# A change to a kernel

A Trainium2 kernel in raw Bass. Each change is traced through the code before it is run; then its result is given, and at the end why.

## The inputs

From the reference program:

~~~python
D_MODEL = 1024
BATCH = 1
SEQ = 256
DEPTH = 2
EPS = 1e-6
D_FF = -(-8 * D_MODEL // (3 * 256)) * 256
POOL_WINDOWS = (2, 4, 8, 16)
POOL_WIDTH = D_MODEL // 2
POOL_GROUP = POOL_WIDTH // len(POOL_WINDOWS)
HGRN_HEADS = 4
HGRN_DK = 128
HGRN_DV = (D_MODEL // 2) // HGRN_HEADS
HGRN_CHUNK = 64
HGRN_KW = HGRN_HEADS * HGRN_DK
HGRN_VW = HGRN_HEADS * HGRN_DV
HYB_IN = POOL_WIDTH + 2 * HGRN_KW + 2 * HGRN_VW
HYB_OUT = POOL_WIDTH + HGRN_VW
DIL_GROUPS = ((128, 1), (512, 4), (2048, 16))
ATT_HEADS_PER_GROUP = 8
ATT_HEAD_DIM = 64
ATT_GROUP_WIDTH = ATT_HEADS_PER_GROUP * ATT_HEAD_DIM
N_ATT_HEADS = len(DIL_GROUPS) * ATT_HEADS_PER_GROUP
ATT_QKV = 3 * len(DIL_GROUPS) * ATT_GROUP_WIDTH
ATT_OUT = ATT_GROUP_WIDTH
REL_BUCKETS = 32
REL_MAX_DIST = 2048
N_HYB = (DEPTH + 1) // 2
N_ATT = DEPTH // 2
HEAD_DIM = 128
BLOCK = 128
GRID_W = 64
NEG_INF = -1e30
RET_HEADS = D_MODEL // 256
RET_DK = 128
RET_DV = 256
RET_CHUNK = 128
RET_THETA = 10000.0
SWA_KV_HEADS = 2
def setup_inputs(seed=0):
    out = dict(first_inputs(seed))
    for name, value in second_inputs(seed + 1).items():
        if name != "x":
            out[name + "_2"] = value
    return out
def setup_inputs(seed=0):
    import zlib
    import numpy as np
    out = dict(_drawn_inputs(seed))
    spreads = {}
    factors = {'ret_norm_2': 4.264,
     'swa_q_norm_2': 8.0,
     'swa_k_norm_2': 8.0,
     'swa_sink_2': 8.0,
     'ax_q_norm_2': 8.0,
     'ax_k_norm_2': 8.0}
    for name, (base, spread) in spreads.items():
        noise = np.random.default_rng([zlib.crc32(name.encode()), seed]).standard_normal(out[name].shape)
        drawn = base * np.exp(spread * noise) if base else spread * noise
        out[name] = __import__('jax').numpy.asarray(drawn.astype(out[name].dtype))
    for name, factor in factors.items():
        out[name] = (out[name] * factor).astype(out[name].dtype)
    return out
~~~

## The kernel

This version passes the check below. Parts that the changes do not touch are left out, as marked.

~~~python
from contextlib import ExitStack
import concourse.bass as bass
from concourse import mybir
F32 = mybir.dt.float32
F32R = mybir.dt.float32r
ALU = mybir.AluOpType
ACT = mybir.ActivationFunctionType
AX = mybir.AxisListType.X
P = 128
S = 256
D = 1024
KD = D // P
# ... lines 13 to 18 left out
RAW = 6
HALF = 1024
# ... lines 21 to 24 left out
DIL_SCALE = DE ** -0.5
# ... lines 26 to 29 left out
FIRST, _n = {}, 0
ADA_FIRST = 8
EARLY = 3
for _name, _k in PHASES:
    FIRST[_name] = _n
# ... lines 35 to 62 left out
def program(nc, t):
    with ExitStack() as ctx:
        s = {name: ctx.enter_context(nc.semaphore(name)) for name in SEMS}
        raw_in = [s[f"raw_in{i}"] for i in range(RAW)]
# ... lines 67 to 70 left out
        ps = ctx.enter_context(nc.psum_tensor("ps", [P, 8, 512], F32))
        raw = sb(ctx, "raw", [P, RAW, 2 * HALF])
# ... lines 73 to 76 left out
        hhi = sb(ctx, "hhi", [P, KD, S], F32R)
        hlo = sb(ctx, "hlo", [P, KD, S], F32R)
        cols = sb(ctx, "cols", [P, NCOLS])
        ident = sb(ctx, "ident", [P, P])
        ones = sb(ctx, "ones", [P, P])
        scol = sb(ctx, "scol", [P, 8, KD])
        shcol = sb(ctx, "shcol", [P, 8, KD])
        sc = sb(ctx, "sc", [P, KD])
        stat = sb(ctx, "stat", [P, 16])
        small = sb(ctx, "small", [P, 6, 16])
        with ExitStack() as first:
            ada_ring = sb(first, "ada_ring", [P, 2, 4, 512])
            acc_a = sb(first, "acc_a", [P, 6 * 512])
            gg = sb(first, "gg", [P, 2, D])
            grow = sb(first, "grow", [P, D])
            with ExitStack() as r:
                xn1 = sb(r, "xn1", [P, 2, D])
# ... lines 94 to 104 left out
            with ExitStack() as r:
                f1 = sb(r, "f1", [P, 12, S])
                tok1 = sb(r, "tok1", [P, 2, 1024])
# ... lines 108 to 153 left out
        def flat(bank, n=2):
            return ps[:, bank:bank + n, :].rearrange("p a b -> p (a b)")
        def col(name, i=0, n=1):
            return cols[:, COLS[name] + i:COLS[name] + i + n]
        def bcast(ap, n):
            return ap.unsqueeze(1).to_broadcast([ap.shape[0], n, ap.shape[1]])
        def row_of(ap, n):
            return bass.AP(ap.tensor, ap.offset, [[0, P], [1, n]])
        SWA_CHUNKS = [24 * S] + [16 * S + 512 * i for i in range(4)]
# ... lines 163 to 168 stand in the diff
        def free_for(b):
            return b - 1 if b > 14 else b - 2
        SWA_SSQ_BANK = (0, 0, 1, 2, 2)
        def y_ready(eng, p, i):
            if i < 3:
                eng.wait_ge(s["y_bank"], 3 * p + i + 1)
            else:
                eng.wait_ge(s["pe_used"], Y_DONE[p])
# ... lines 177 to 179 left out
        def turned_ps(j, k):
            banks = TURN_BANKS[j]
            second = banks[k] in banks[:k]
            return ps[:, banks[k], second * S:(second + 1) * S]
        def bank_last(j, k):
            return max(i for i in range(KD) if TURN_BANKS[j][i] == TURN_BANKS[j][k])
        def h32_slot(j, k):
            return xn_of(j)[1][:, (k // 2) % 2, (k % 2) * S:(k % 2 + 1) * S]
# ... lines 188 to 192 left out
        def next_halves(j):
            H0 = Y_DONE[j - 1]
            return H0 + 2, H0 + 3
# ... lines 196 to 205 stand in the diff
        def dl_tile1(hd):
            return flat(3 + 3 * hd)[:, 0:768]
        def dl_tile0(hd):
# ... lines 209 to 232 left out
        def src_cols(w, col0, kh):
            return w[kh * 512:(kh + 1) * 512, bass.ds(col0, 512)].rearrange("(k p) n -> p k n", p=P), 4
# ... lines 235 to 240 left out
        HYB = [("A", 0, 0), ("B", 1024, 4), ("B", 512, 0), ("A", 1536, 512), ("B", 2048, 8)]
        QKV_B = [("B", 0, 0), ("B", 512, 4), ("B", 1024, 8)]
        QKV_A = [("A", 3072, 0), ("A", 3584, 512), ("A", 4096, 1024)]
        EVEN = [("M", 4096, (24, 1024)), ("B", 3072, 16), ("B", 3584, 20), ("A", 1024, 0), ("A", 1536, 512),
                ("B", 0, 0), ("B", 512, 4), ("B", 2048, 8), ("B", 2560, 12)]
        ODD = [("M", 1024, (8, 0)), ("B", 0, 0), ("B", 512, 4)]
# ... lines 247 to 261 stand in the diff
                for b, (_, col0, _) in enumerate(blocks):
                    for kh in range(2):
                        load(n + 2 * b + kh, it, src_cols(w, col0 + step * it, kh))
            def swiglu(n, layer):
                wi, wo = ffn_in[layer], ffn_out[layer]
                load(n, 0, src_up(wi, 0))
                load(n + 1, 0, src_up(wi, FF))
                with sp.Fori(0, (NG1 - 1) // 2) as i:
# ... lines 270 to 274 left out
            def mlp(n, layer, iters):
                wi, wo = up2[layer], down2[layer]
                load(n, 0, src_up(wi, 0))
                with sp.Fori(0, iters) as i:
                    for j in range(3):
                        load(n + 1 + 2 * j, i, src_up(wi, (3 * i + j + 1) * GW))
                        load(n + 2 + 2 * j, i, src_down(wo, (3 * i + j) * GW))
                for g in range(3 * iters, NG2):
# ... lines 283 to 293 stand in the diff
            proj(FIRST["qkv"], t["att_w_qkv"][0], QKV_A)
            with sp.Fori(0, 2) as i:
                proj(FIRST["qkv"] + 6, t["att_w_qkv"][0], QKV_B, i, 1536)
            for c in range(2):
                load(FIRST["att_out"] + c, 0, src_down(t["att_w_out"][0], c * 2 * P))
            swiglu(FIRST["ffn1"], 1)
            proj(FIRST["even_in"], t["w_in_even_2"][0], EVEN)
# ... lines 301 to 307 left out
            for i in range(4):
                tt, c = i // 2, slice((i % 2) * 512, (i % 2 + 1) * 512)
                sp.wait_ge(s["x_ready"], 4 * 7 + i + 1)
                sp.dma_start(t["out"][0, tt * P:(tt + 1) * P, c], x[:, tt, c]).then_inc(s["out_done"], 16)
            sp.wait_ge(s["out_done"], 64)
        @block.gpsimd
        def _(pool):
            def ada_blocks(first, blocks):
                for i, (j, n) in enumerate(blocks):
                    b = first + i
                    for kh in range(2):
                        if b:
                            pool.wait_ge(s["ada_step"], 8 * (b - 1) + 4 * (kh + 1))
                        src, _ = src_cols(t["ada_w"][j // 2, j % 2], n, kh)
# ... lines 322 to 325 left out
            def gain_row(j):
                if j:
                    pool.wait_ge(s["gates_ready"], j)
                pool.dma_start(grow[:, :], row_of(t["norm_post"][j // 2, j % 2], D)).then_inc(s["grow_in"], 16)
            pool.memset(att1[:, :, :], 0.0).then_inc(s["att_zero"], 1)
            SHIFT_SCALE, GATE = [0, 512, 1024, 1536], [2048, 2560]
            pool.wait_ge(s["ada_used"], ADA_FIRST)
# ... lines 333 to 348 left out
            pool.wait_ge(s["hlo_ready"], 8 * 3)
# ... lines 350 to 356 left out
            pool.wait_ge(s["hlo_ready"], 8 * 5)
# ... lines 358 to 367 left out
            pool.wait_ge(s["hlo_ready"], 8 * 7)
# ... lines 369 to 371 left out
        def _(act):
            A = nc.scalar
            def split(H, it=0):
                if isinstance(it, int) and H >= HALVES:
                    return
                n, h = H // 2, H % 2
                if h == 0:
                    act.wait_ge(raw_in[slot(n)], in_count(n) + 16 * it)
                if H >= 4:
                    act.wait_ge(s["pe_used"], H - 3 + 12 * it)
                A.copy(whi[:, H % 4, :], raw[:, slot(n), h * HALF:(h + 1) * HALF]).then_inc(s["hi_ready"], 1)
            def evac(b, done, kind, dst, f, tok, it=0, per=0):
                act.wait_ge(s["pe_used"], done + 12 * it)
                pair = pair_of(b)
                if kind == "B":
                    out = f[:, bass.ds(dst + per * it, 4), :].rearrange("p a b -> p (a b)")
                    A.copy(out, flat(pair)).then_inc(s["proj_free"], 1)
                elif kind == "A":
                    A.copy(tok[:, :, dst:dst + 512], ps[:, pair:pair + 2, :]).then_inc(s["proj_free"], 1)
                else:
                    A.copy(f[:, dst[0]:dst[0] + 2, :].rearrange("p a b -> p (a b)"), ps[:, pair, :])
                    A.copy(tok[:, :, dst[1]:dst[1] + 256], ps[:, pair + 1, :].rearrange("p (a b) -> p a b", a=2)) \
                        .then_inc(s["proj_free"], 1)
            def proj(name, blocks, f, tok, at=0, it=0, per=0, last=None):
                for b, (kind, _, dst) in enumerate(blocks):
                    for q in range(4):
                        if b == last and q == 3:
                            evac(BLOCK0[name] + at + b, 2 * FIRST[name] + 4 * (at + b + 1), kind, dst, f, tok, it, per)
                        split(2 * (FIRST[name] + 2 * (at + b)) + 4 + q, it)
                    if b != last:
                        evac(BLOCK0[name] + at + b, 2 * FIRST[name] + 4 * (at + b + 1), kind, dst, f, tok, it, per)
# ... lines 403 to 405 left out
            def rsqrt(dst, src, scale, sem_ln, n_ln, sem_r):
                A.activation(dst, src, ACT.Ln, bias=eps[:, 0:1], scale=scale).then_inc(sem_ln, 1)
                act.wait_ge(sem_ln, n_ln)
                A.activation(dst, dst, ACT.Exp, scale=-0.5).then_inc(sem_r, 1)
# ... lines 410 to 419 left out
            def square_x(j, i):
                c = slice((i % 2) * 512, (i % 2 + 1) * 512)
                act.wait_ge(s["x_ready"], 4 * (j - 1) + i + 1) if j else act.wait_ge(s["x_in"], 16)
                A.activation(xn_of(j)[0][:, i // 2, c], x[:, i // 2, c], ACT.Square,
                             accum_out=stat[:, 4 + i:5 + i]).then_inc(s["ssq_x"], 1)
            def root(dst, half, total, sem_mean, n, sem_root):
                act.wait_ge(s[sem_mean], n)
                small_n[0] += 1
                A.activation(dst, half, ACT.Ln, bias=total, scale=1.0 / D).then_inc(s["act_step"], 1)
                act.wait_ge(s["act_step"], small_n[0])
                A.activation(dst, dst, ACT.Exp, scale=-0.5).then_inc(s[sem_root], 1)
# ... lines 431 to 434 left out
            def root_x(j, tt):
                act.wait_ge(s["ssq_x"], 4 * j + 2 * tt + 2)
                root(small[:, 5, 3 + tt:4 + tt], stat[:, 5 + 2 * tt:6 + 2 * tt], small[:, 5, 7 + tt:8 + tt],
                     "mean_x", 2 * j + tt + 1, "root_x")
            def norms(j):
                if j in (1, 2, 3, 4):
                    square_y(j - 1, 0)
                    square_y(j - 1, 1)
                    root_y(j - 1, 0)
                    square_y(j - 1, 2)
                    square_x(j, 0)
                    square_y(j - 1, 3)
                    root_y(j - 1, 1)
                else:
                    square_x(j, 0)
                square_x(j, 1)
                root_x(j, 0)
# ... lines 452 to 476 stand in the diff
                H0, G = 2 * n, NG1 * call
                def body(g, it=0, before=range(2), after=range(2, 6)):
                    early = isinstance(it, int) and g < 2
# ... lines 480 to 486 left out
                    A.copy(hidhi1[:, g % 2, :], hid1[:, g % 2, :]).then_inc(s["hhid_hi"], 1)
# ... lines 488 to 526 left out
            act.dma_start(vtab[:, :], t["vtab"]).then_inc(s["const_in"], 16)
            act.dma_start(voh[:, :], t["voh"]).then_inc(s["const_in"], 16)
            act.wait_ge(s["cols_in"], 16)
# ... lines 530 to 535 stand in the diff
                             scale=1.0 / DIL_SCALE).then_inc(s["vec_dil_c"], 1)
            act.wait_ge(s["vec_dil"], 4)
            A.copy(vrow[:, 3 * VLEN_DIL:], ps[0:8, 7, :]).then_inc(s["vec_dil_c"], 1)
            act.wait_ge(s["vec_dil_c"], 4)
# ... lines 540 to 562 stand in the diff
                                 scale=-1.0).then_inc(s["sig_ready"], 1)
                    act.wait_ge(s["sig_ready"], 1)
                    A.activation(fl[:, 1024:2048], fl[:, 1024:2048], ACT.Sigmoid).then_inc(s["sig_ready"], 1)
                    tables(SILU)
                    act.wait_ge(s["pool_d"], 1)
                    A.copy(pooled[:, :, :].rearrange("p a b -> p (a b)"), flat(6)).then_inc(s["pool_dc"], 1)
                    act.wait_ge(s["lb_done"], 1)
                    act.wait_ge(s["sig_ready"], 2)
                    for h in range(HL):
                        a = h * S
                        A.activation(bandqk[:, 1024 + a:1024 + a + S], sq1[:, h, :], ACT.Copy,
                                     scale=small[:, 4, 4 + h:5 + h])
                        ins = A.activation(fl[:, 1024 + a:1024 + a + S], fl[:, 1024 + a:1024 + a + S], ACT.Identity,
                                           bias=small[:, 4, h:h + 1], scale=small[:, 4, 4 + h:5 + h])
                    ins.then_inc(s["hg_prep"], 1)
            act.wait_ge(s["proj_free"], 3)
            A.activation(fl[:, 0:1024], fl[:, 0:1024], ACT.Silu).then_inc(s["sig_ready"], 1)
            act.wait_ge(s["pool_y"], 1)
            for g in range(4):
                A.activation(y1[:, g, :], ps[:, 6 + g // 2, (g % 2) * S:(g % 2 + 1) * S], ACT.Copy,
                             scale=col("pool_scale", g)).then_inc(s["pool_yc"], 1)
            def level_copies(lv):
# ... lines 585 to 591 left out
                A.copy(kn[:, :, 1, :], k4[:, :, 1, :]).then_inc(s["hg_copied"], 1)
# ... lines 593 to 616 left out
            A.copy(att1o[:, :, :].rearrange("p a b -> p (a b)"), ps[:, 2, :]).then_inc(s["hg_merged"], 1)
            act.wait_ge(s["proj_free"], 5)
# ... lines 619 to 642 left out
            def dl_exp(p, hd, tt):
                a, n, k = (0, 768, 4 * p + 2 * hd) if tt else (768, 384, 4 * p + 2 * hd + 1)
                act.wait_ge(s["dl_z"], k + 1)
                A.activation(prob2[:, p % 2, hd, a:a + n], prob2[:, p % 2, hd, a:a + n], ACT.Exp, scale=-1.0,
                             bias=small[:, 0, k:k + 1], accum_out=small[:, 1, k:k + 1]).then_inc(s["dl_e"], 1)
            def dl_copy(p, i):
                j0, j1 = dl_unit(i)
                act.wait_ge(s["dl_t"], 5 * p + i + 1)
                A.copy(pt2[:, j0 * P:j1 * P], dl_turned(p, i)).then_inc(s["dl_tc"], 1)
# ... lines 652 to 695 left out
            def sw_exp(h):
# ... lines 697 to 701 left out
                A.activation(small[:, 3, 2 * h:2 * h + 2], small[:, 0, 2 * h:2 * h + 2], ACT.Exp,
                             bias=sinkt[:, h:h + 1]).then_inc(s["sw_sink"], 1)
# ... lines 704 to 865 left out
            def ax_exp(h):
# ... lines 867 to 869 left out
                for u in range(2):
                    A.activation(prob3[:, h % 3, u * S:(u + 1) * S], ps[:, h % 2, u * S:(u + 1) * S], ACT.Exp,
                                 bias=small[:, 0, 2 * h + u:2 * h + u + 1],
                                 accum_out=small[:, 1, 2 * h + u:2 * h + u + 1]).then_inc(s["ax_e"], 1)
            def ax_copy(h):
# ... lines 875 to 877 left out
                A.copy(pt4[:, h % 2, :], ps[:, 2, :]).then_inc(s["ax_tc"], 1)
            def ax_yhi(i):
                act.wait_ge(s["ax_o"], 2 * i + 2)
                A.copy(y3[i], ps[:, 3, :]).then_inc(s["ax_hi"], 1)
# ... lines 882 to 940 left out
        def _(dve):
            V = nc.vector
            steps = [0]
            def link(ins):
                steps[0] += 1
                ins.then_inc(s["dve_step"], 1)
                dve.wait_ge(s["dve_step"], steps[0])
            def split(H, it=0):
                if isinstance(it, int) and H >= HALVES:
                    return
                n, h = H // 2, H % 2
                dve.wait_ge(s["hi_ready"], H + 1 + 12 * it)
                V.tensor_tensor(wlo[:, H % 4, :], raw[:, slot(n), h * HALF:(h + 1) * HALF],
                                whi[:, H % 4, :].bitcast(F32), ALU.subtract).then_inc(s["lo_ready"], 1)
            def ada_item(acc, b, n, k, it=0):
                kh, kk = k // 4, k % 4
# ... lines 957 to 959 left out
                if k == 0:
                    ins = V.tensor_scalar(out, ada_ring[:, kh, kk, :], sc[:, k:k + 1], None, ALU.mult)
                else:
                    dve.wait_ge(s["ada_step"], 8 * b + k + 16 * it)
                    ins = V.scalar_tensor_tensor(out=out, in0=ada_ring[:, kh, kk, :], scalar=sc[:, k:k + 1],
                                                 in1=out, op0=ALU.mult, op1=ALU.add)
                ins.then_inc(s["ada_step"], 1)
            def ada_part(acc, b, n, kh, it=0):
# ... lines 968 to 977 stand in the diff
                    else:
                        ins = V.scalar_tensor_tensor(out=out, in0=w, scalar=sc[:, k:k + 1], in1=out, op0=ALU.mult,
                                                     op1=ALU.add)
                    if kk != mine[-1]:
                        link(ins)
                ins.then_inc(s["ada_used"], 1)
                dve.wait_ge(s["ada_used"], a + 1)
# ... lines 985 to 987 left out
            def mod_cols(j, bank):
                dve.wait_ge(s["cols_sum"], 4 + j)
                V.tensor_tensor(shcol[:, j, :], ps[:, bank, 0:8], col("b_shift", 8 * j, 8), ALU.add)
                link(V.tensor_tensor(scol[:, j, :], ps[:, bank, 8:16], col("b_scale", 8 * j, 8), ALU.add))
# ... lines 992 to 998 stand in the diff
                V.tensor_tensor(gg[:, j % 2, :], flat(bank), gg[:, j % 2, :], ALU.add).then_inc(s["gate_added"], 1)
            def gate_gain(j):
                dve.wait_ge(s["gate_added"], j + 1)
                dve.wait_ge(s["grow_in"], 16 * (j + 1))
                V.tensor_tensor(gg[:, j % 2, :], gg[:, j % 2, :], grow[:, :], ALU.mult).then_inc(s["gates_ready"], 1)
# ... lines 1004 to 1009 left out
            def mean_y(p, tt):
                dve.wait_ge(s["ssq_y"], 4 * p + 2 * tt + 1)
                V.tensor_scalar(small[:, 5, 5 + tt:6 + tt], stat[:, 2 * tt:2 * tt + 1], 1.0 / D, EPS, ALU.mult,
                                ALU.add).then_inc(s["mean_y"], 1)
            def mean_x(j, tt):
                dve.wait_ge(s["ssq_x"], 4 * j + 2 * tt + 1)
                V.tensor_scalar(small[:, 5, 7 + tt:8 + tt], stat[:, 4 + 2 * tt:5 + 2 * tt], 1.0 / D, EPS, ALU.mult,
                                ALU.add).then_inc(s["mean_x"], 1)
# ... lines 1018 to 1023 left out
            def update_x(p, tt):
                dve.wait_ge(s["root_y"], 2 * p + tt + 1)
                dve.wait_ge(s["y_gated"], 4 * p + 2 * tt + 2)
                for i in (2 * tt, 2 * tt + 1):
                    V.scalar_tensor_tensor(out=x[:, tt, cols_of(i)], in0=xn_of(p)[1][:, i % 2, :],
                                           scalar=r_y[:, tt:tt + 1], in1=x[:, tt, cols_of(i)], op0=ALU.mult,
                                           op1=ALU.add).then_inc(s["x_ready"], 1)
# ... lines 1031 to 1034 left out
            def scaled_x(j, tt, lo, hi):
                dve.wait_ge(s["root_x"], 2 * j + tt + 1)
                V.tensor_scalar(xn_of(j)[0][:, tt, lo:hi], x[:, tt, lo:hi], r_x[:, tt:tt + 1], None, ALU.mult) \
                    .then_inc(s["xn_ready"], 1)
            def renew(j, bank=None):
# ... lines 1040 to 1053 left out
                elif j:
                    add_y(p, 0)
                    add_y(p, 1)
                    mean_x(j, 0)
                    add_y(p, 2)
                    add_y(p, 3)
                scaled_x(j, 0, 0, D)
# ... lines 1061 to 1087 stand in the diff
                for b in range(len(blocks)):
                    for q in range(4):
                        split(2 * (FIRST[name] + 2 * (at + b)) + 4 + q, it)
# ... lines 1091 to 1093 left out
            def swiglu(n, call, modulations=False):
                H0, G = 2 * n, NG1 * call
                def body(g, it=0, before=range(2), after=range(2, 6), ada=None):
# ... lines 1097 to 1101 left out
                    V.tensor_tensor(hidlo1[:, g % 2, :], hid1[:, g % 2, :], hidhi1[:, g % 2, :].bitcast(F32),
                                    ALU.subtract).then_inc(s["hhid_lo"], 1)
# ... lines 1104 to 1127 left out
            def mlp(n, call, iters):
                H0, G = 2 * n, NG2 * call
                def body(g, it=0, splits=range(4)):
                    dve.wait_ge(s["mhid_hi"], G + g + 1 + 3 * it)
                    V.tensor_tensor(hidlo2[:, g % 3, :], hid2[:, g % 3, :], hidhi2[:, g % 3, :].bitcast(F32),
                                    ALU.subtract).then_inc(s["mhid_lo"], 1)
# ... lines 1134 to 1142 left out
            V.memset(ones[:, :], 1.0)
            V.memset(shcol[:, :, :], 0.0)
            V.memset(small[:, 5, :], EPS).then_inc(s["one_ready"], 1)
            dve.wait_ge(s["cols_in"], 16)
            dve.wait_ge(s["one_ready"], 1)
            V.tensor_copy(scol[:, 4:8, :].rearrange("p a b -> p (a b)"), col("g_two", 0, 32))
            link(V.tensor_scalar(col("ax_q"), col("ax_q"), HEAD_SCALE, None, ALU.mult))
# ... lines 1150 to 1164 stand in the diff
            link(V.tensor_tensor(lbt[:, 4:8], stat[:, 12:16], lbt[:, 0:4], ALU.mult))
            link(V.tensor_tensor(lbt[:, 0:4], lbt[:, 4:8], lbt[:, 4:8], ALU.subtract))
            link(V.tensor_scalar(lbt[:, 0:4], lbt[:, 0:4], 0.0, None, ALU.max))
# ... lines 1168 to 1176 stand in the diff
                if q == 1:
                    ada_part(acc_a, 2, 512 * 2, 0)
            dve.wait_ge(s["hg_prep"], 1)
            dve.wait_ge(s["sig_ready"], 3)
            V.tensor_tensor(QG, fl[:, 0:1024], fl[:, 1024:2048], ALU.mult).then_inc(s["hg_prep"], 1)
# ... lines 1182 to 1191 left out
            def level(lv):
# ... lines 1193 to 1204 left out
                V.tensor_tensor(tot[1][:, 0:nb], t3[:, :, 0], t3[:, :, 1], ALU.mult).then_inc(s["hg_step"], 1)
# ... lines 1206 to 1222 left out
            for c in range(2):
# ... lines 1224 to 1228 left out
                V.tensor_tensor(yv, yv, fl[:, 2048 + 512 * c:2560 + 512 * c], ALU.mult).then_inc(s["hg_fin"], 1)
            for c in range(2):
                dve.wait_ge(s["hyb_hi"], c + 2)
                V.tensor_tensor(hlo[:, 4 + 2 * c:6 + 2 * c, :], y1[:, 4 + 2 * c:6 + 2 * c, :],
                                hhi[:, 4 + 2 * c:6 + 2 * c, :].bitcast(F32), ALU.subtract).then_inc(s["hyb_lo"], 1)
# ... lines 1234 to 1253 left out
            def dl_scores(p, hd):
# ... lines 1255 to 1259 left out
                for tt, a, n in ((1, 0, 768), (0, 768, 384)):
# ... lines 1261 to 1265 left out
                    V.tensor_tensor_reduce(out=out.rearrange("p (g s) -> p g s", g=DG), in0=src, in1=win,
                                           scale=-DIL_SCALE, scalar=3.0e38, op0=ALU.add, op1=ALU.min,
# ... lines 1268 to 1594 left out
        def _(pe):
            def mm(out, lhsT, rhs, first=True, last=True):
                return pe.matmul(out, lhsT, rhs, start=first, stop=last, skip_group_check=True)
# ... lines 1598 to 1611 left out
            def proj(name, blocks, at=0, it=0, j=None):
                for i, (kind, _, _) in enumerate(blocks):
                    b = BLOCK0[name] + at + i
                    pair = pair_of(b)
                    H0 = 2 * (FIRST[name] + 2 * (at + i))
                    if b >= 3:
                        pe.wait_ge(s["proj_free"], free_for(b) + 3 * it)
                    for h in range(4):
                        proj_half(kind, pair, H0 + h, h, it, j if i == 0 else None)
            def proj_half(kind, pair, H, h, it=0, j=None, parts=(0, 1)):
                wh, wl = half(H, it, 2)
                for kk in parts:
                    k = 2 * h + kk
                    if j is not None:
                        turned_in(8 * j + k + 1)
                    first, last = k == 0, k == KD - 1
                    if kind in "BM":
                        for ft in range(4 if kind == "B" else 2):
                            c = slice(ft * P, (ft + 1) * P)
                            m = three(ps[:, pair + ft // 2, (ft % 2) * S:(ft % 2 + 1) * S],
                                      wh[:, kk, c], wl[:, kk, c], hhi[:, k, :], hlo[:, k, :],
                                      first and ft % 2 == 0, last and ft % 2 == 1)
                    if kind in "AM":
                        for tt in range(2):
                            ts = slice(tt * P, (tt + 1) * P)
                            c = slice(0, 512) if kind == "A" else slice(256, 512)
                            out = ps[:, pair + tt, :] if kind == "A" else \
                                ps[:, pair + 1, tt * S:(tt + 1) * S]
                            m = three(out, hhi[:, k, ts], hlo[:, k, ts], wh[:, kk, c], wl[:, kk, c],
                                      first and (kind == "A" or tt == 0), last and (kind == "A" or tt == 1))
                if parts[-1] == 1:
                    m.then_inc(s["pe_used"], 1)
# ... lines 1644 to 1679 left out
            def out_proj(name, n, yhi, ylo, at=0, first=True, last=True):
                for c in range(n):
                    H0, hi, lo = 2 * (FIRST[name] + at + c), yhi[:, 2 * c:2 * c + 2, :], ylo[:, 2 * c:2 * c + 2, :]
# ... lines 1683 to 1686 left out
            def sum_cols(acc, n, bank, tiles=range(16), warm=None):
# ... lines 1688 to 1691 left out
                m.then_inc(s["cols_sum"], 1)
# ... lines 1693 to 1696 left out
            def turn(j, warm=0):
                xn, _ = xn_of(j)
                keep_warm(warm, {1: 1, 2: 0, 3: 1, 4: 0}.get(j, 3))
                for tt in range(2):
                    for k in range(KD):
                        if k == 0 or tt == 1 and k == 2:
                            pe.wait_ge(s["xn_ready"], 3 * j + 1 + tt + k // 2)
                        m = pe.transpose(turned_ps(j, k)[:, tt * P:(tt + 1) * P],
                                         xn[:, tt, k * P:(k + 1) * P], ident[:, :])
                        if tt == 1:
                            m.then_inc(s["turned"], 1)
# ... lines 1708 to 1731 left out
            def mlp(n, call, j, iters):
                H0, G = 2 * n, NG2 * call
                def body(g, it=0):
# ... lines 1735 to 1740 left out
                    hi, lo = hid_c(hidhi2, g % 3), hid_c(hidlo2, g % 3)
# ... lines 1742 to 1750 left out
                        body(g, i)
                for g in range(3 * iters, NG2):
                    body(g)
# ... lines 1754 to 1772 stand in the diff
            pe.wait_ge(s["sil_c"], 1)
            ada_cols(0)
            warm_ones(8)
            pe.wait_ge(s["const_in"], 48)
            for g in range(DG):
# ... lines 1778 to 1796 stand in the diff
                for i in range(2):
                    m = mm(ps[:, 6 + g // 2, (g % 2) * S:(g % 2 + 1) * S], tok1[:, i, g * P:(g + 1) * P],
                           bandqk[:, (i * 4 + g) * S:(i * 4 + g + 1) * S], i == 0, i == 1)
            m.then_inc(s["pool_d"], 1)
            proj("hyb_in", HYB[2:3], 2)
            qs = f1[:, 0:4, :].rearrange("p a b -> p (a b)")
            def level_scores(lv):
# ... lines 1804 to 1811 left out
                if lv == NM - 1:
                    pe.wait_ge(s["proj_free"], 4)
# ... lines 1814 to 1818 left out
                for c in range(2 * HL):
                    cs = slice(c * P, (c + 1) * P)
                    m = mm(ps[:, bank + c // 4, (c % 4) * P:(c % 4 + 1) * P], KR[:, cs], (QG if lv else qs)[:, cs])
                m.then_inc(s["hg_scores"], 1)
# ... lines 1823 to 1830 stand in the diff
                        m = mm(ps[:, 6 + g // 2, (g % 2) * S:(g % 2 + 1) * S], poolw[:, g, :], pooled[:, g, :])
                    m.then_inc(s["pool_y"], 1)
                level_scores(i)
            QG, KR = hgrn_factors(NM)
            pe.wait_ge(s["proj_free"], 5)
# ... lines 1836 to 1873 left out
            pe.wait_ge(s["proj_free"], 13)
# ... lines 1875 to 2034 left out
            def even_out(e):
                hi, lo = (yhi3, ylo3) if e < 8 else (hhi, hlo)
# ... lines 2037 to 2244 left out
def constants():
# ... lines 2246 to 2284 left out
    def rotation(half):
        r = np.zeros((P, P), f)
        for j in range(P):
            low = j % (2 * half) < half
# ... lines 2289 to 2335 left out
~~~

## The check

Each version is built for the chip and then run in the instruction-level simulator with its race detector on. The run must end, and the outputs must be finite and agree with the reference within bounds. A version can fail by a data race, a semaphore race, a deadlock, NaN or inf, wrong values, a read of memory that it has not written, or a refusal by the build. The simulator fills memory that was never written with NaN and refuses most reads of bytes that still belong to an earlier tile.

## Change 1, to the kernel above

~~~diff
--- before.py
+++ after.py
@@ -163,6 +163,8 @@
         AX_CHUNKS = [8 * S] + [512 * i for i in range(4)]
         AX_SSQ_BANK, AX_ROT_BANK = (0, 0, 1, 6, 7), (1, 2, 3, 0, 1)
         def pair_of(b):
+            if b in (1, 2):
+                return (4, 2)[b - 1]
             if b < 14:
                 return 2 * (b % 3)
             return 4 + 2 * ((b - (14 if b < 23 else 23)) % 2)
@@ -196,10 +198,17 @@
         SPLITS = {NG2 - 2: range(2), NG2 - 1: range(-2, 0)}
         def xn_of(j):
             return (xn1, h321) if j < 4 else (xn2, h322)
+        ADA_POS, HYB_POS = (0, 1, 2, 3, 6, 7, 8, 9), (4, 5, 10, 11)
+        def pos(n):
+            return HYB_POS[n] if n < 4 else n + ADA_FIRST
         def slot(n):
-            return (n + ADA_FIRST) % RAW
+            return pos(n) % RAW
         def in_count(n):
-            return 16 * ((n + ADA_FIRST) // RAW + 1)
+            return 16 * (pos(n) // RAW + 1)
+        def ada_raw(a):
+            return raw[:, ADA_POS[a] % RAW, :]
+        def ada_raw_in(eng, a):
+            eng.wait_ge(raw_in[ADA_POS[a] % RAW], 16 * (ADA_POS[a] // RAW + 1))
         ada_flat = ada_ring[:, :, :, :].rearrange("p a b c -> p (a b c)")
         pt2, yd = ada_flat[:, 0:20 * P], ada_flat[:, 20 * P:20 * P + S]
         DL_BIAS = [s["dl_bias0"], s["dl_bias1"]]
@@ -247,15 +256,25 @@
         block = ctx.enter_context(nc.Block())
         @block.sync
         def _(sp):
+            def vacated(p):
+                if p in ADA_POS:
+                    sp.wait_ge(s["ada_used"], ADA_POS.index(p) + 1)
+                    sp.wait_ge(s["ada_pe"], ADA_POS.index(p) + 1)
+                elif p >= 0:
+                    sp.wait_ge(s["lo_ready"], 2 * HYB_POS.index(p) + 2)
+            def load_ada(a):
+                vacated(ADA_POS[a] - RAW)
+                ap, k = src_cols(t["ada_w"][0, 0], (a // 2 % 2) * 1024 + (a // 4) * 512, a % 2)
+                sp.dma_start(ada_raw(a).rearrange("p (k n) -> p k n", k=k), ap) \
+                    .then_inc(raw_in[ADA_POS[a] % RAW], 16)
             def load(n, it, src):
                 ap, k = src
-                if isinstance(it, int) and EARLY <= n < FIRST["ffn0"]:
+                if isinstance(it, int) and 4 <= n < FIRST["ffn0"]:
                     sp.wait_ge(s["lo_ready"], 2 * (n - EARLY) + 2)
-                if n >= RAW:
+                if n >= 10:
                     sp.wait_ge(s["lo_ready"], 2 * (n - RAW) + 2 + 12 * it)
-                elif n + ADA_FIRST >= RAW:
-                    sp.wait_ge(s["ada_used"], n + ADA_FIRST - RAW + 1)
-                    sp.wait_ge(s["ada_pe"], n + ADA_FIRST - RAW + 1)
+                else:
+                    vacated(pos(n) - RAW)
                 dst = raw[:, slot(n), :].rearrange("p (k n) -> p k n", k=k)
                 sp.dma_start(dst, ap).then_inc(raw_in[slot(n)], 16)
             def proj(n, w, blocks, it=0, step=0):
@@ -283,11 +302,16 @@
                     if g + 1 < NG2:
                         load(n + 1 + 2 * g, 0, src_up(wi, (g + 1) * GW))
                     load(n + min(2 + 2 * g, 2 * NG2 - 1), 0, src_down(wo, g * GW))
-            for a in range(ADA_FIRST):
-                load(a - ADA_FIRST, 0, src_cols(t["ada_w"][0, 0], (a // 2) * 512, a % 2))
-                if a == 3:
-                    sp.dma_start(x[:, :, :], t["x"][0].rearrange("(t p) n -> p t n", p=P)).then_inc(s["x_in"], 16)
-            proj(FIRST["hyb_in"], t["hyb_w_in"][0], HYB)
+            sp.dma_start(x[:, :, :], t["x"][0].rearrange("(t p) n -> p t n", p=P)).then_inc(s["x_in"], 16)
+            for a in range(4):
+                load_ada(a)
+            for b in range(2):
+                load(b, 0, src_cols(t["hyb_w_in"][0], HYB[b][1], 0))
+            for a in range(4, ADA_FIRST):
+                load_ada(a)
+            for b in range(2):
+                load(2 + b, 0, src_cols(t["hyb_w_in"][0], HYB[b][1], 1))
+            proj(FIRST["hyb_in"] + 4, t["hyb_w_in"][0], HYB[2:])
             for c in range(4):
                 load(FIRST["hyb_out"] + c, 0, src_down(t["hyb_w_out"][0], c * 2 * P))
             swiglu(FIRST["ffn0"], 0)
@@ -452,25 +476,27 @@
                 square_x(j, 2)
                 square_x(j, 3)
                 root_x(j, 1)
+            def chunk(j, k):
+                if j < 4 and k % 2:
+                    act.wait_ge(s["h32_ready"], 4 * j + k // 2 + 1)
+                    A.copy(hhi[:, k, :], h32_slot(j, k)).then_inc(s["hhi_ready"], 1)
+                elif j < 4:
+                    act.wait_ge(s["turned"], 8 * j + bank_last(j, k) + 1)
+                    if k >= 4:
+                        act.wait_ge(s["hlo_ready"], 8 * j + k - 3)
+                    A.activation(h32_slot(j, k), turned_ps(j, k), ACT.Identity, bias=shcol[:, j, k:k + 1],
+                                 scale=scol[:, j, k:k + 1])
+                    A.activation(hhi[:, k, :], turned_ps(j, k), ACT.Identity, bias=shcol[:, j, k:k + 1],
+                                 scale=scol[:, j, k:k + 1]).then_inc(s["hhi_ready"], 1)
+                else:
+                    act.wait_ge(s["turned"], 8 * j + bank_last(j, k) + 1)
+                    A.activation(hhi[:, k, :], turned_ps(j, k), ACT.Copy,
+                                 scale=scol[:, j, k:k + 1]).then_inc(s["hhi_ready"], 1)
             def pre(j):
                 if j < 4:
-                    act.wait_ge(s["mod_ready"], j + 1)
+                    act.wait_ge(s["mod_ready"], j + 2)
                 for k in range(KD):
-                    if j < 4 and k % 2:
-                        act.wait_ge(s["h32_ready"], 4 * j + k // 2 + 1)
-                        A.copy(hhi[:, k, :], h32_slot(j, k)).then_inc(s["hhi_ready"], 1)
-                    elif j < 4:
-                        act.wait_ge(s["turned"], 8 * j + bank_last(j, k) + 1)
-                        if k >= 4:
-                            act.wait_ge(s["hlo_ready"], 8 * j + k - 3)
-                        A.activation(h32_slot(j, k), turned_ps(j, k), ACT.Identity, bias=shcol[:, j, k:k + 1],
-                                     scale=scol[:, j, k:k + 1])
-                        A.activation(hhi[:, k, :], turned_ps(j, k), ACT.Identity, bias=shcol[:, j, k:k + 1],
-                                     scale=scol[:, j, k:k + 1]).then_inc(s["hhi_ready"], 1)
-                    else:
-                        act.wait_ge(s["turned"], 8 * j + bank_last(j, k) + 1)
-                        A.activation(hhi[:, k, :], turned_ps(j, k), ACT.Copy,
-                                     scale=scol[:, j, k:k + 1]).then_inc(s["hhi_ready"], 1)
+                    chunk(j, k)
                     for H in splits_after(j, k):
                         split(H)
             def swiglu(n, call):
@@ -530,6 +556,12 @@
             A.activation(sc[:, :], col("c", 0, 8), ACT.Silu).then_inc(s["sil_c"], 1)
             tables(LN_EXP)
             act.wait_ge(s["one_ready"], 1)
+            norms(0)
+            for tt, lo, hi in ((0, 0, D), (1, 0, 256), (1, 256, D)):
+                act.wait_ge(s["root_x"], tt + 1)
+                act.wait_ge(s["ssq_x"], 2 * tt + 2)
+                A.activation(xn1[:, tt, lo:hi], x[:, tt, lo:hi], ACT.Copy,
+                             scale=small[:, 5, 3 + tt:4 + tt]).then_inc(s["xn_ready"], 1)
             for g in range(3):
                 act.wait_ge(s["vec_dil"], g + 1)
                 A.activation(vrow[:, g * VLEN_DIL:(g + 1) * VLEN_DIL], ps[0:8, 4 + g, 0:VLEN_DIL], ACT.Copy,
@@ -540,23 +572,36 @@
             act.dma_start(t["vec_dil"].rearrange("g h n -> h g n"),
                           vrow[:, 0:3 * VLEN_DIL].rearrange("h (g n) -> h g n", g=3)).then_inc(s["vec_out"], 16)
             act.dma_start(t["vec_swa"], vrow[:, 3 * VLEN_DIL:]).then_inc(s["vec_out"], 16)
-            norms(0)
-            for tt, lo, hi in ((0, 0, D), (1, 0, 256), (1, 256, D)):
-                act.wait_ge(s["root_x"], tt + 1)
-                act.wait_ge(s["ssq_x"], 2 * tt + 2)
-                A.activation(xn1[:, tt, lo:hi], x[:, tt, lo:hi], ACT.Copy,
-                             scale=small[:, 5, 3 + tt:4 + tt]).then_inc(s["xn_ready"], 1)
             split(0)
-            pre(0)
+            act.wait_ge(s["mod_ready"], 1)
+            chunk(0, 0)
+            chunk(0, 1)
+            split(1)
+            chunk(0, 2)
+            chunk(0, 3)
+            split(2)
+            split(3)
             act.wait_ge(s["lb_step"], 1)
             A.activation(stat[:, 12:16], stat[:, 8:12], ACT.Exp).then_inc(s["lb_act"], 1)
             act.wait_ge(s["vec_out"], 32)
             act.dma_start(masks[:, :, :], t["masks"]).then_inc(s["band_in"], 16)
             act.dma_start(bandqk[:, :], t["band"]).then_inc(s["band_in"], 16)
             act.dma_start(poolw[:, :, :], t["pool_w"][0].rearrange("g c d -> c g d")).then_inc(s["band_in"], 16)
+            split(4)
+            split(5)
+            act.wait_ge(s["mod_ready"], 2)
+            for i in range(4, KD):
+                chunk(0, i)
+            for H in range(6, 10):
+                split(H)
+            evac(0, 6, *HYB[0][::2], f1, tok1)
+            split(10)
+            split(11)
+            evac(1, 8, *HYB[1][::2], f1, tok1)
             fl = f1[:, :, :].rearrange("p a b -> p (a b)")
-            for b in range(3):
-                proj("hyb_in", HYB[b:b + 1], f1, tok1, b)
+            for b in range(1, 3):
+                if b == 2:
+                    proj("hyb_in", HYB[b:b + 1], f1, tok1, b)
                 if b == 1:
                     act.wait_ge(s["proj_free"], 2)
                     A.activation(sq1[:, :, :].rearrange("p a b -> p (a b)"), fl[:, 1024:2048], ACT.Sigmoid,
@@ -968,10 +1013,10 @@
                 for kk in range(4):
                     ada_item(acc, b, n, 4 * kh + kk, it)
             def ada_first(a):
-                dve.wait_ge(raw_in[a % RAW], 16 * (a // RAW + 1))
+                ada_raw_in(dve, a)
                 mine = [kk for kk in range(4) if kk not in ada_direct(a)]
                 for kk in mine:
-                    k, w = 4 * (a % 2) + kk, raw[:, a % RAW, kk * 512:(kk + 1) * 512]
+                    k, w = 4 * (a % 2) + kk, ada_raw(a)[:, kk * 512:(kk + 1) * 512]
                     out = acc_a[:, (a // 2) * 512:(a // 2 + 1) * 512]
                     if k == 0:
                         ins = V.tensor_scalar(out, w, sc[:, k:k + 1], None, ALU.mult)
@@ -992,7 +1037,16 @@
                 V.scalar_tensor_tensor(out=scol[:, j, :], in0=scol[:, j, :], scalar=1.0,
                                        in1=col("g_pre", 8 * j, 8), op0=ALU.add, op1=ALU.mult) \
                     .then_inc(s["mod_ready"], 1)
-                dve.wait_ge(s["mod_ready"], j + 1)
+                dve.wait_ge(s["mod_ready"], j + 2)
+            def mod_first(part):
+                c = slice(4 * part, 4 * part + 4)
+                dve.wait_ge(s["cols_sum"], 2 * part + 2)
+                V.tensor_tensor(shcol[:, 0, c], ps[:, 2 + part, 0:4], col("b_shift", 4 * part, 4), ALU.add)
+                link(V.tensor_tensor(scol[:, 0, c], ps[:, 2 + part, 4:8], col("b_scale", 4 * part, 4), ALU.add))
+                V.scalar_tensor_tensor(out=scol[:, 0, c], in0=scol[:, 0, c], scalar=1.0,
+                                       in1=col("g_pre", 4 * part, 4), op0=ALU.add, op1=ALU.mult) \
+                    .then_inc(s["mod_ready"], 1)
+                dve.wait_ge(s["mod_ready"], part + 1)
             def gate_add(j, bank):
                 dve.wait_ge(s["gates_sum"], j + 1)
                 dve.wait_ge(s[f"wrow_in{j % 2}"], 16 * (j // 2 + 1))
@@ -1061,27 +1115,28 @@
                 mean_x(j, 1)
                 scaled_x(j, 1, 0, 256)
                 scaled_x(j, 1, 256, D)
+            def shifted(j, k):
+                dve.wait_ge(s["turned"], 8 * j + bank_last(j, k) + 1)
+                if k >= 4:
+                    dve.wait_ge(s["hlo_ready"], 8 * j + k - 3)
+                V.tensor_scalar(h32_slot(j, k), turned_ps(j, k), scol[:, j, k:k + 1], shcol[:, j, k:k + 1],
+                                ALU.mult, ALU.add).then_inc(s["h32_ready"], 1)
+            def low(j, k):
+                lo, hi = hlo[:, k, :], hhi[:, k, :].bitcast(F32)
+                if j < 4:
+                    dve.wait_ge(s["hhi_ready"], 8 * j + k + 1)
+                    V.tensor_tensor(lo, h32_slot(j, k), hi, ALU.subtract).then_inc(s["hlo_ready"], 1)
+                else:
+                    dve.wait_ge(s["hhi_ready"], 8 * j + bank_last(j, k) + 1)
+                    V.scalar_tensor_tensor(out=lo, in0=turned_ps(j, k), scalar=scol[:, j, k:k + 1], in1=hi,
+                                           op0=ALU.mult, op1=ALU.subtract).then_inc(s["hlo_ready"], 1)
             def pre(j):
-                def shifted(k):
-                    dve.wait_ge(s["turned"], 8 * j + bank_last(j, k) + 1)
-                    if k >= 4:
-                        dve.wait_ge(s["hlo_ready"], 8 * j + k - 3)
-                    V.tensor_scalar(h32_slot(j, k), turned_ps(j, k), scol[:, j, k:k + 1], shcol[:, j, k:k + 1],
-                                    ALU.mult, ALU.add).then_inc(s["h32_ready"], 1)
                 if j < 4:
-                    shifted(1)
+                    shifted(j, 1)
                 for k in range(KD):
-                    lo = hlo[:, k, :]
-                    hi = hhi[:, k, :].bitcast(F32)
-                    if j < 4:
-                        dve.wait_ge(s["hhi_ready"], 8 * j + k + 1)
-                        V.tensor_tensor(lo, h32_slot(j, k), hi, ALU.subtract).then_inc(s["hlo_ready"], 1)
-                        if k % 2 == 0 and k + 3 < KD:
-                            shifted(k + 3)
-                    else:
-                        dve.wait_ge(s["hhi_ready"], 8 * j + bank_last(j, k) + 1)
-                        V.scalar_tensor_tensor(out=lo, in0=turned_ps(j, k), scalar=scol[:, j, k:k + 1], in1=hi,
-                                               op0=ALU.mult, op1=ALU.subtract).then_inc(s["hlo_ready"], 1)
+                    low(j, k)
+                    if j < 4 and k % 2 == 0 and k + 3 < KD:
+                        shifted(j, k + 3)
                     for H in splits_after(j, k):
                         split(H)
             def proj(name, blocks, at=0, it=0):
@@ -1150,15 +1205,36 @@
             link(V.tensor_scalar(col("swa_q"), col("swa_q"), HEAD_SCALE, None, ALU.mult))
             V.tensor_tensor(stat[:, 8:12], col("lb", 0, 4), col("lb", 0, 4), ALU.subtract).then_inc(s["lb_step"], 1)
             dve.wait_ge(s["sil_c"], 1)
+            mean_x(0, 0)
+            mean_x(0, 1)
             for a in range(4):
                 ada_first(a)
-            mean_x(0, 0)
-            mean_x(0, 1)
-            for a in range(4, ADA_FIRST):
-                ada_first(a)
-            mod_cols(0, 0)
+            mod_first(0)
+            shifted(0, 1)
             split(0)
-            pre(0)
+            low(0, 0)
+            low(0, 1)
+            shifted(0, 3)
+            split(1)
+            low(0, 2)
+            low(0, 3)
+            ada_first(4)
+            split(2)
+            ada_first(5)
+            split(3)
+            ada_first(6)
+            ada_first(7)
+            split(4)
+            mod_first(1)
+            shifted(0, 5)
+            low(0, 4)
+            low(0, 5)
+            shifted(0, 7)
+            split(5)
+            low(0, 6)
+            low(0, 7)
+            split(6)
+            split(7)
             lbt = small[:, 4, :]
             dve.wait_ge(s["lb_act"], 1)
             link(V.reciprocal(lbt[:, 0:4], stat[:, 12:16]))
@@ -1168,9 +1244,11 @@
             V.tensor_scalar(lbt[:, 4:8], lbt[:, 0:4], -1.0, 1.0, ALU.mult, ALU.add).then_inc(s["lb_done"], 1)
             QG = bandqk[:, 0:1024]
             fl = f1[:, :, :].rearrange("p a b -> p (a b)")
-            proj("hyb_in", HYB[0:1], 0)
+            split(8)
+            split(9)
             ada_block(acc_a, 0, 0)
-            proj("hyb_in", HYB[1:2], 1)
+            split(10)
+            split(11)
             ada_block(acc_a, 1, 512)
             for q in range(4):
                 split(2 * (FIRST["hyb_in"] + 4) + 4 + q)
@@ -1754,19 +1832,23 @@
             def add_cols(nb):
                 pe.wait_ge(s["ada_used"], 2 * nb + 2)
                 for i in range(4 * nb, 4 * nb + 4):
-                    m = mm(ps[:, 0, i:i + 1], acc_a[:, i * P:(i + 1) * P], ones[:, 0:1], False, True)
+                    c = i % 8
+                    m = mm(ps[:, 2 + nb // 2, c:c + 1], acc_a[:, i * P:(i + 1) * P], ones[:, 0:1], False, True)
                 m.then_inc(s["cols_sum"], 1)
             def warm_ones(n):
                 for _ in range(n):
                     mm(ps[:, 1, 0:P], ones[:, :], ones[:, :])
+            def warm_cols(n):
+                for _ in range(n):
+                    mm(ps[:, 3, 2 * P:3 * P], ones[:, :], ones[:, :], False, False)
             def ada_cols(a):
-                pe.wait_ge(raw_in[a % RAW], 16 * (a // RAW + 1))
+                ada_raw_in(pe, a)
                 for kk in ada_direct(a):
                     k = 4 * (a % 2) + kk
                     for i in range(4):
-                        c = 4 * (a // 2) + i
-                        m = mm(ps[:, 0, c:c + 1], raw[:, a % RAW, kk * 512 + i * P:kk * 512 + (i + 1) * P],
-                               sc[:, k:k + 1], a == 0 and i == 0, False)
+                        c = 4 * (a // 2 % 2) + i
+                        m = mm(ps[:, 2 + a // 4, c:c + 1], ada_raw(a)[:, kk * 512 + i * P:kk * 512 + (i + 1) * P],
+                               sc[:, k:k + 1], a % 4 == 0 and i == 0, False)
                 m.then_inc(s["ada_pe"], 1)
             pe.wait_ge(s["one_ready"], 1)
             warm_ones(24)
@@ -1778,19 +1860,33 @@
                 mm(ps[0:8, 4 + g, 0:VLEN_DIL], vtab[:, 8 * g:8 * g + 8], voh[:, g * VLEN_DIL:(g + 1) * VLEN_DIL]) \
                     .then_inc(s["vec_dil"], 1)
             mm(ps[0:8, 7, :], vtab[:, 24:32], voh[:, 3 * VLEN_DIL:]).then_inc(s["vec_dil"], 1)
-            for a in range(1, ADA_FIRST):
-                ada_cols(a)
-                warm_ones(2)
-                if a in (3, 5):
-                    add_cols(a // 2 - 1)
-                if a == 5:
-                    pe.wait_ge(s["vec_dil_c"], 4)
-                    turn(0)
-                if a == 6:
-                    add_cols(2)
+            warm_ones(4)
+            ada_cols(1)
+            warm_ones(4)
+            add_cols(0)
+            ada_cols(2)
+            pe.wait_ge(s["vec_dil_c"], 4)
+            turn(0)
+            ada_cols(3)
+            warm_ones(6)
+            add_cols(1)
+            warm_ones(12)
+            for h in range(2):
+                proj_half(HYB[0][0], pair_of(0), h, h, 0, 0)
+            ada_cols(4)
+            proj_half(HYB[1][0], pair_of(1), 2, 0)
+            ada_cols(5)
+            add_cols(2)
+            proj_half(HYB[1][0], pair_of(1), 3, 1)
+            ada_cols(6)
+            ada_cols(7)
+            warm_cols(4)
             add_cols(3)
-            warm_ones(12)
-            proj("hyb_in", HYB[0:2], j=0)
+            warm_cols(8)
+            for h in range(2, 4):
+                proj_half(HYB[0][0], pair_of(0), h + 2, h, 0, 0)
+            for h in range(2, 4):
+                proj_half(HYB[1][0], pair_of(1), h + 4, h)
             pe.wait_ge(s["proj_free"], 1)
             pe.wait_ge(s["band_in"], 48)
             for g in range(4):
@@ -1823,8 +1919,8 @@
             for i in range(8):
                 b = 3 + i // 4
                 if i % 4 == 0:
-                    pe.wait_ge(s["proj_free"], b - 2)
-                proj_half(HYB[b][0], 2 * (b % 3), 2 * FIRST["hyb_in"] + 12 + i, i % 4)
+                    pe.wait_ge(s["proj_free"], (1, 3)[b - 3])
+                proj_half(HYB[b][0], pair_of(b), 2 * FIRST["hyb_in"] + 12 + i, i % 4)
                 if i == 0:
                     pe.wait_ge(s["pool_dc"], 1)
                     for g in range(4):
~~~

### Trace

1. The hunks, in order.
- `pair_of`: block 1 moves to PSUM banks 4-5, block 2 to 2-3.
- `pos`, `slot`, `in_count`, `ada_raw`, `ada_raw_in`: new raw slot and count mapping.
- sync: `vacated`, `load_ada`, new `load` waits, x loaded first, hyb halves interleaved with ada.
- ACT: `chunk` split out of `pre`, `mod_ready` target j+2, norms(0) and xn1 before the vrow copies, hand-ordered splits, chunks and evacs.
- DVE: `ada_first` reads `ada_raw`; `mod_first` reads bank 2+part; `shifted` and `low` hoisted; hand-ordered start.
- PE: `add_cols` and `ada_cols` write banks 2 and 3; new `warm_cols` on bank 3; turn(0) earlier; halves reordered; `proj_free` (1, 3).

2. Raw slots. Ada 0-3 sit at positions 0-3, hyb n=0,1 at 4,5, ada 4-7 at 6-9 (slots 0-3), n=2,3 at 10,11 (slots 4,5), and n=4 at 12 (slot 0). Counts: slot 0 sees 16 (ada 0), 32 (ada 4), 48 (n=4), and `in_count(4)` is 16*(12//6+1)=48. Slot 4 sees n=0 at 16, n=2 at 32, n=8 (position 16) at 48. Each slot has its own semaphore, as the Trainium skill's DMA page asks of transfers in flight.

3. Reuse of slots. `load(4)` calls `vacated(6)`, giving `ada_used`>=5 and `ada_pe`>=5, the readers of ada 4. `load(2)` calls `vacated(4)`, giving `lo_ready`>=2, which covers H0 and H1. `load(3)` needs 4. `load(8)` calls `vacated(10)`, giving 2*2+2=6, which covers n=2. `load(10)` waits for 2*4+2=10, the release of n=4. All overwrites are guarded.

4. Does weight order match use? n=0 is block 0 kh 0, n=1 block 1 kh 0, n=2 block 0 kh 1, n=3 block 1 kh 1. PE runs H0,H1 as block 0 h 0,1; H2,H3 as block 1 h 0,1; H4,H5 as block 0 h 2,3; H6,H7 as block 1 h 2,3. The calls `proj_half(..., h + 2, h, 0, 0)` and `(..., h + 4, h)` give exactly these. `pe_used` therefore still counts H in order, and `evac(0, 6)` and `evac(1, 8)` match it. `HYB[b][::2]` yields (kind, dst).

5. Ada columns. Loads take columns 0, 1024, 512, 1536 for the pairs a=0,2,4,6. PE puts a=0,1 into bank 2 c0-3, a=2,3 into c4-7, a=4,5 into bank 3 c0-3, a=6,7 into c4-7. `add_cols` agrees through `i % 8` and `2 + nb // 2`. `mod_first` reads shift in 0:4, scale in 4:8, with biases at 4*part. The start flag fires once per kk at a=0 and a=4. If `ada_direct(4)` held two entries, the second start would clear column bits. `ada_direct` is left out, so nothing is concluded.

6. Does `mod_ready` shift consistently? `mod_first` makes it 2; `mod_cols(1)` makes it 3 and waits j+2=3; `pre(1)` waits 3. `cols_sum` is awaited at 2 and 4, then 4+j for later j. These counts agree.

7. Could the new start deadlock? DVE issues mean_x, then ada 0-3. ACT does norms, xn1, the vrow copies and split(0), then waits `mod_ready`>=1. PE gets vec_dil, add_cols(0), turn(0), ada_cols(3), add_cols(1). DVE `shifted(0, 1)` needs only turned. `chunk(0,1)` gets `h32_ready` 1, split(1) follows, and `chunk(0,3)` gets `h32_ready` 2. Sync's n=2 gets `lo_ready` 2. ACT split(4) needs `pe_used` 1, and H0 needs only early chunks. DVE split(4) gets hi_ready 5. PE's add_cols(3) needs `ada_used` 8, which DVE issues before split(4). ACT's wait for `mod_ready` 2 follows split(5), whose `pe_used` 2 is H1. split(6) and split(7) on ACT need `pe_used` 3 and 4, from H2 and H3. There is no cycle.

8. Block 1 in banks 4-5. The first write is H2, after H0 and H1 ran with j=0 and waited for chunks 0-3. `TURN_BANKS[0]` is left out; if chunks 0-3 lie in banks 4-5, the readers are finished. turn(0) waits `vec_dil_c` 4, which frees banks 4-7, so the turned data plausibly lives there. Not decided from print.

9. Banks 2-3 for block 2: `proj` has no `proj_free` wait at b=2. Its H8 comes after H4 and H5, which waited for chunks 4-7; those needed `mod_ready` 2, after DVE's read of both banks. Block 4, on pair 2, waits `proj_free` 3, the evac of block 2. Block 3 waits 1. Both hold.

10. Warm-up neighbours. Before the change, fillers wrote bank 1 while DVE read bank 0. Now PE issues `warm_cols(4)`, `add_cols(3)`, `warm_cols(8)`, all on bank 3: `mm(ps[:, 3, 2 * P:3 * P], ...)`. `add_cols(3)` raises `cols_sum` to 4. DVE waits `cols_sum`>=4 and reads `ps[:, 3, 0:4]` and `ps[:, 3, 4:8]`. Does anything hold the eight later fillers until that read ends? The next PE wait stands in the proj_half after them; nothing lies between `add_cols(3)` and `warm_cols(8)`. Nothing makes DVE wait for them either.

11. Do distinct columns save it? The Trainium skill's PSUM page says a TensorE write and a VectorE read in one bank and quadrant at once collide even on disjoint columns. Both span all 128 partitions. Split(4) may delay DVE, but it does not order the two. The code's own `bank_last` waits, which hold a reader until its bank's last transpose, show that elsewhere whole banks are kept apart. `warm_cols(4)` itself is ordered before the read by PE's in-order completion.

12. Bank 2 by contrast: after `add_cols(1)` come `warm_ones(12)` on bank 1, H0-H1 on banks 0-1, and ada_cols(4) on bank 3. mod_first(0) meets no writer.

13. Band DMAs now precede chunks 4-7. They still wait `vec_out` 32; whether bandqk overlaps xn1 or h321 lies in left-out lines. evac(0) into tok1 waits for `pe_used` 6, past all `hlo` chunks.

14. Weighing: counts, slots and waits hold. The one printed fault is `warm_cols(8)` writing bank 3 unordered with `mod_first(1)` reading it, a PSUM bank conflict. The remaining doubts are hidden tables. The forecast is a data race, with some chance that the detector goes by bytes and lets it pass.

Verdict before the run: it fails with a data race (chance of passing: 36 in 100).

### Result

The version failed with a data race.

~~~text
PsumBankConflict: PSUM bank conflict (core 0): DVE READ(ps) and the earlier PE WRITE(ps) both use PSUM bank 3, partitions 0-31, and nothing orders them: the earlier instruction is PE instruction #210 and engine DVE is only synchronized with PE instructions through #202.
Prior Instruction I-5119 :  PE Matmult out=[dt.float32@ps_set+1792:[[4096, 128], [1, 128]]] in=[dt.float32@ones_set:[[128, 128], [1, 128]], dt.float32@ones_set:[[128, 128], [1, 128]]] start_tensor_calc=False stop_tensor_calc=False tile_size=(128, 128) tile_position=(0, 0) 
Current Instruction I-2898 : DVE TensorTensor wait:S[cols_sum]>=4 out=[dt.float32@shcol_set+4:[[64, 128], [1, 4]]] in=[dt.float32@ps_set+1536:[[4096, 128], [1, 4]], dt.float32@cols_set+44:[[157, 128], [1, 4]]] op=AluOpType.add 
~~~

## Trying a fix

Steps 10 and 11 found it. PE #210, `ps_set+1792` (bank 3, column 256), is a filler of `warm_cols(8)`; I-2898 is the shift read of `mod_first(1)`, ordered only through #202, the end of `add_cols(3)`. Those fillers need another bank; bank 2 is already read.

~~~diff
--- before.py
+++ after.py
@@ -1839,7 +1839,7 @@
                 for _ in range(n):
                     mm(ps[:, 1, 0:P], ones[:, :], ones[:, :])
-            def warm_cols(n):
+            def warm_cols(n, bank=3):
                 for _ in range(n):
-                    mm(ps[:, 3, 2 * P:3 * P], ones[:, :], ones[:, :], False, False)
+                    mm(ps[:, bank, 2 * P:3 * P], ones[:, :], ones[:, :], False, False)
             def ada_cols(a):
                 ada_raw_in(pe, a)
@@ -1883,5 +1883,5 @@
             warm_cols(4)
             add_cols(3)
-            warm_cols(8)
+            warm_cols(8, 2)
             for h in range(2, 4):
                 proj_half(HYB[0][0], pair_of(0), h + 2, h, 0, 0)
~~~

`mod_first(0)` reads bank 2 before DVE issues `ada_first(4)` to `ada_first(7)`, and `add_cols(3)` waits for `ada_used` 8, so the moved fillers follow that read. Block 2 writes bank 2 later in PE order and starts its groups afresh. No count changes. The remaining risk is a second fault in left-out lines: `TURN_BANKS[0]`, or a band buffer that overlaps `xn1` under the earlier DMAs. A pass is more likely than not. Chance of passing: 75 in 100.

The patched version passed the check.

The run confirms that with the eight later fillers in bank 2 the check finds neither this conflict nor another fault; the patched version was not run on a chip. The patch cures the fault: no access to bank 3 is left beside the read in `mod_first(1)`, no wait is added, and all fillers stay. `TURN_BANKS[0]` and the band buffer were named in the forecast as doubts about left-out lines, and the check raised nothing there.

## Why change 1 failed

The rule goes by bank and quadrant: the Trainium skill's PSUM page says that a TensorE write and a VectorE read there at once collide even at disjoint columns. Before the change the fillers wrote bank 1 and the modulation columns were read from bank 0.

On a chip an overlap would raise PSUM_COLLISION and may return wrong shift or scale data (not run).

The trace in hindsight. Step 10 decided it, and step 11 gave the rule.

Step 14's doubt, that the detector might go by bytes, is settled: it names the bank. Steps 5, 8 and 13 left points open on unprinted lines (`ada_direct`, `TURN_BANKS`, what `bandqk` overlaps). The patched version keeps those lines and passes, so the check raises nothing there. Step 8's "plausibly" was a guess.

To carry over. When filler matmuls are added or moved behind a matmul whose semaphore releases a VectorE or ScalarE access of PSUM, compare the bank and quadrant of each filler with that access, not its columns. Where both are the same, look for a wait that orders the two.
